# Reworked kernel opening: the first gain vector merged with the input load, a third half-split weight unit, and a new source for the PE warm-up matmuls

A Trainium2 kernel in raw Bass, reviewed for correctness before it was run.

## The reference

~~~python
import jax, jax.numpy as jnp
from jax import lax
import numpy as np
D_MODEL = 2048
BATCH = 1
SEQ = 256
DEPTH = 2
N_MIXERS = 2
EPS = 1e-6
CHUNK = 128
GMLP_WIDTH = D_MODEL
GMLP_GROUP = 128
GMLP_GROUPS = GMLP_WIDTH // GMLP_GROUP
HEAD_DIM = 128
HEADS_PER_GROUP = D_MODEL // 256
DILATION_CONFIGS = ((128, 1), (512, 4), (2048, 16))
N_DIL = len(DILATION_CONFIGS)
ATTN_WIDTH = HEADS_PER_GROUP * HEAD_DIM
QKV_WIDTH = 3 * N_DIL * ATTN_WIDTH
ROT_DIM = HEAD_DIM // 4
ROPE_THETA = 500000.0
FFN_DIM = 5632
CONV_WIDTH = 3
kernel_name = "hybrid_gmlp_dilated_attn_convffn"
def rms_norm(x, g):
    xf = x.astype(jnp.float32)
    y = xf * lax.rsqrt(jnp.mean(xf * xf, axis=-1, keepdims=True) + EPS)
    return (y * g.astype(jnp.float32)).astype(x.dtype)
def layer_norm(x, g, b):
    xf = x.astype(jnp.float32)
    mu = jnp.mean(xf, axis=-1, keepdims=True)
    xc = xf - mu
    var = jnp.mean(xc * xc, axis=-1, keepdims=True)
    y = xc * lax.rsqrt(var + EPS) * g.astype(jnp.float32) + b.astype(jnp.float32)
    return y.astype(x.dtype)
def rotary_tables(seq):
    pos = jnp.arange(seq, dtype=jnp.float32)
    inv = jnp.float32(ROPE_THETA) ** (-jnp.arange(0, ROT_DIM, 2, dtype=jnp.float32) / ROT_DIM)
    ang = pos[:, None] * inv[None, :]
    return jnp.cos(ang), jnp.sin(ang)
def apply_partial_rope(t, cos, sin):
    half = ROT_DIM // 2
    c = cos[None, :, None, None, :].astype(t.dtype)
    s = sin[None, :, None, None, :].astype(t.dtype)
    t1 = t[..., :half]
    t2 = t[..., half:ROT_DIM]
    return jnp.concatenate([t1 * c - t2 * s, t1 * s + t2 * c, t[..., ROT_DIM:]], axis=-1)
def gmlp_chunk_mixer(h, w_in, ln_g, ln_b, w_s, b_s, w_out):
    B, S, _ = h.shape
    z = jax.nn.gelu(h @ w_in)
    u, v = jnp.split(z, 2, axis=-1)
    v = layer_norm(v, ln_g, ln_b)
    vc = v.reshape(B, S // CHUNK, CHUNK, GMLP_GROUPS, GMLP_GROUP)
    causal = jnp.tril(jnp.ones((CHUNK, CHUNK), dtype=bool))
    ws = jnp.where(causal[None], w_s, 0).astype(v.dtype)
    mixed = jnp.einsum('gts,bnsgc->bntgc', ws, vc) + b_s.T[None, None, :, :, None].astype(v.dtype)
    return (u * mixed.reshape(B, S, GMLP_WIDTH)) @ w_out
def dilated_group_attention(q, k, v, window, dilation):
    B, S, H, E = q.shape
    d = dilation
    wb = window // dilation
    L = S // d
    nb = -(-L // wb)
    Lp = nb * wb
    pad_end = ((0, 0), (0, Lp - L), (0, 0), (0, 0), (0, 0))
    pad_front = ((0, 0), (wb, 0), (0, 0), (0, 0), (0, 0))
    def strided(t):
        return jnp.pad(t.reshape(B, L, d, H, E), pad_end)
    def context(t):
        tp = jnp.pad(t, pad_front).reshape(B, nb + 1, wb, d, H, E)
        return jnp.concatenate([tp[:, :-1], tp[:, 1:]], axis=2)
    qb = strided(q).reshape(B, nb, wb, d, H, E)
    kc = context(strided(k))
    vc = context(strided(v))
    s = jnp.einsum('bnqrhe,bnkrhe->bnrhqk', qb, kc).astype(jnp.float32) * (HEAD_DIM ** -0.5)
    qi = jnp.arange(wb)[:, None]
    kj = jnp.arange(2 * wb)[None, :]
    dist = wb + qi - kj
    band = (dist >= 0) & (dist <= wb)
    key_sub = jnp.arange(nb)[:, None] * wb - wb + jnp.arange(2 * wb)[None, :]
    mask = band[None] & (key_sub >= 0)[:, None, :]
    s = jnp.where(mask[None, :, None, None], s, -jnp.inf)
    m = jnp.max(s, axis=-1, keepdims=True)
    p = jnp.exp(s - m)
    den = jnp.sum(p, axis=-1, keepdims=True)
    lse = (m + jnp.log(den))[..., 0]
    o = jnp.einsum('bnrhqk,bnkrhe->bnqrhe', p / den, vc.astype(jnp.float32))
    o = o.reshape(B, Lp, d, H, E)[:, :L].reshape(B, S, H, E)
    lse = jnp.transpose(lse, (0, 1, 4, 2, 3)).reshape(B, Lp, d, H)[:, :L].reshape(B, S, H)
    return o, lse
def dilated_attention_mixer(h, w_qkv, w_o, cos, sin):
    B, S, _ = h.shape
    qkv = (h @ w_qkv).reshape(B, S, 3, N_DIL, HEADS_PER_GROUP, HEAD_DIM)
    q = apply_partial_rope(qkv[:, :, 0], cos, sin)
    k = apply_partial_rope(qkv[:, :, 1], cos, sin)
    v = qkv[:, :, 2]
    outs, lses = [], []
    for g, (window, dilation) in enumerate(DILATION_CONFIGS):
        o_g, l_g = dilated_group_attention(q[:, :, g], k[:, :, g], v[:, :, g], window, dilation)
        outs.append(o_g)
        lses.append(l_g)
    wts = jax.nn.softmax(jnp.stack(lses), axis=0)
    o = jnp.einsum('gbsh,gbshe->bshe', wts, jnp.stack(outs))
    return o.reshape(B, S, ATTN_WIDTH).astype(h.dtype) @ w_o
def conv_ffn(h, w_gate, w_up, conv_w, conv_b, w_down):
    g = h @ w_gate
    g = lax.conv_general_dilated(
        g, conv_w[:, None, :].astype(g.dtype), window_strides=(1,),
        padding=[(CONV_WIDTH - 1, 0)], dimension_numbers=('NWC', 'WIO', 'NWC'),
        feature_group_count=FFN_DIM) + conv_b.astype(g.dtype)
    return (jax.nn.silu(g) * (h @ w_up)) @ w_down
def setup_inputs(seed: int = 0) -> dict:
    key = jax.random.key(seed)
    ks = jax.random.split(key, 24)
    n_a = (DEPTH + 1) // 2
    n_b = DEPTH // 2
    f32 = jnp.float32
    def dense(k, shape, fan_in):
        return jax.random.normal(k, shape, f32) * (fan_in ** -0.5)
    def gain(k, shape):
        return 1.0 + 0.02 * jax.random.normal(k, shape, f32)
    return {
        "x": jax.random.normal(ks[0], (BATCH, SEQ, D_MODEL), f32),
        "a_ln": gain(ks[1], (n_a, D_MODEL)),
        "a_w_in": dense(ks[2], (n_a, D_MODEL, 2 * GMLP_WIDTH), D_MODEL),
        "a_sgu_ln_g": gain(ks[3], (n_a, GMLP_WIDTH)),
        "a_sgu_ln_b": 0.02 * jax.random.normal(ks[4], (n_a, GMLP_WIDTH), f32),
        "a_w_s": dense(ks[5], (n_a, GMLP_GROUPS, CHUNK, CHUNK), CHUNK),
        "a_b_s": gain(ks[6], (n_a, GMLP_GROUPS, CHUNK)),
        "a_w_out": dense(ks[7], (n_a, GMLP_WIDTH, D_MODEL), GMLP_WIDTH),
        "b_ln": gain(ks[8], (n_b, D_MODEL)),
        "b_w_qkv": dense(ks[9], (n_b, D_MODEL, QKV_WIDTH), D_MODEL),
        "b_w_o": dense(ks[10], (n_b, ATTN_WIDTH, D_MODEL), ATTN_WIDTH),
        "ffn_ln": gain(ks[11], (DEPTH, D_MODEL)),
        "ffn_w_gate": dense(ks[12], (DEPTH, D_MODEL, FFN_DIM), D_MODEL),
        "ffn_w_up": dense(ks[13], (DEPTH, D_MODEL, FFN_DIM), D_MODEL),
        "ffn_conv_w": dense(ks[14], (DEPTH, CONV_WIDTH, FFN_DIM), CONV_WIDTH),
        "ffn_conv_b": 0.02 * jax.random.normal(ks[15], (DEPTH, FFN_DIM), f32),
        "ffn_w_down": dense(ks[16], (DEPTH, FFN_DIM, D_MODEL), FFN_DIM),
        "final_ln": gain(ks[17], (D_MODEL,)),
    }
def reference(x, a_ln, a_w_in, a_sgu_ln_g, a_sgu_ln_b, a_w_s, a_b_s, a_w_out,
              b_ln, b_w_qkv, b_w_o, ffn_ln, ffn_w_gate, ffn_w_up, ffn_conv_w,
              ffn_conv_b, ffn_w_down, final_ln):
    cos, sin = rotary_tables(x.shape[1])
    h = x
    for i in range(DEPTH):
        j = i // N_MIXERS
        if i % N_MIXERS == 0:
            h = h + gmlp_chunk_mixer(rms_norm(h, a_ln[j]), a_w_in[j], a_sgu_ln_g[j],
                                     a_sgu_ln_b[j], a_w_s[j], a_b_s[j], a_w_out[j])
        else:
            h = h + dilated_attention_mixer(rms_norm(h, b_ln[j]), b_w_qkv[j], b_w_o[j], cos, sin)
        h = h + conv_ffn(rms_norm(h, ffn_ln[i]), ffn_w_gate[i], ffn_w_up[i],
                         ffn_conv_w[i], ffn_conv_b[i], ffn_w_down[i])
    return rms_norm(h, final_ln)
_drawn_inputs = setup_inputs
def setup_inputs(seed=0):
    import zlib
    import numpy as np
    out = dict(_drawn_inputs(seed))
    spreads = {}
    factors = {'a_ln': 3.035,
     'a_sgu_ln_g': 7.091,
     'a_sgu_ln_b': 6.998,
     'a_b_s': 4.583,
     'b_ln': 8.0,
     'ffn_ln': 3.277,
     'ffn_conv_b': 4.669,
     'final_ln': 2.82}
    for name, (base, spread) in spreads.items():
        noise = np.random.default_rng([zlib.crc32(name.encode()), seed]).standard_normal(out[name].shape)
        drawn = base * np.exp(spread * noise) if base else spread * noise
        out[name] = __import__('jax').numpy.asarray(drawn.astype(out[name].dtype))
    for name, factor in factors.items():
        out[name] = (out[name] * factor).astype(out[name].dtype)
    return out
~~~

## The kernel before

This version passed the check below.

Parts that the change does not touch are left out, as marked.

~~~python
from contextlib import ExitStack
import numpy as np
import concourse.bass as bass
from concourse import mybir
F32 = mybir.dt.float32
F32R = mybir.dt.float32r
BF16 = mybir.dt.bfloat16
U16 = mybir.dt.uint16
ACT = mybir.ActivationFunctionType
ALU = mybir.AluOpType
AX_X = mybir.AxisListType.X
P = 128
S = 256
D = 2048
KT = D // P
FFN = 5632
FB = FFN // P
HEADS = 8
GROUPS = 3
E = 128
CHUNK = 128
EPS = 1e-6
ROT = E // 4
HALF = ROT // 2
THETA = 500000.0
DILATIONS = ((128, 1), (512, 4), (2048, 16))
MASKED = -1e30
UT = 8
RING = 4
AHEAD = 2
UC = UT * P
U_V = 0
U_U = U_V + KT * KT // UT
U_AO = U_U + KT * KT // UT
U_F0 = U_AO + KT * KT // UT
U_D0 = U_F0 + 2 * FB * KT // UT
U_QKV = U_D0 + KT * FB // UT
V_TILES = 4
V_BLOCKS = HEADS * GROUPS // V_TILES
V_UNITS = V_TILES * KT // UT
V_FIRST = V_BLOCKS - 2
QK_BLOCKS = 2 * GROUPS * HEADS // V_TILES
U_HEADS = U_QKV + V_FIRST * V_UNITS
HEAD_STEPS = (QK_BLOCKS + 2) * V_UNITS
U_VLAST = U_HEADS + QK_BLOCKS * V_UNITS
U_WO = U_HEADS + HEAD_STEPS
U_F1 = U_WO + KT * HEADS // UT
U_D1 = U_F1 + 2 * FB * KT // UT
UNITS = U_D1 + KT * FB // UT
P_AO = 0
P_F0 = P_AO + KT // 2
P_D0 = P_F0
P_QKV = P_D0 + KT // 2
P_WO = P_QKV
P_F1 = P_WO + KT // 2
P_D1 = P_F1
X_LOADS = KT // 2
BESIDE = 2
ABREAST = 3
HALVED = 2
SQUARED_EARLY = {4: 0, 5: 1, 8: 2, 10: 3}
SQUARED_AT = {10: (4, 5), 11: (6, 7)}
COLS = 4 * P
BLOCKS = D // COLS
BLOCK_UNITS = KT * 4 // UT
V_ORDER = [(c, n) for n in range(BESIDE) for c in range(ABREAST)] + \
    [(c, n) for c in range(ABREAST) for n in range(BESIDE, BLOCK_UNITS)] + \
    [(c, n) for c in range(ABREAST, BLOCKS) for n in range(BLOCK_UNITS)]
V_DONE = [1 + max(u for u, (b, _) in enumerate(V_ORDER) if b == c) for c in range(BLOCKS)]
X_UNITS = [V_ORDER.index((0, n)) for n in range(BLOCK_UNITS)]
OPENING = X_UNITS[-1] + 1
SKEW = 32
LINE = 256
LAST_UNITS = FB * 4 // UT
ENDING = RING
MIX_AT = {12: 0, 16: 1, 21: 2, 28: 3}
U_GATE_AT = (16, 19, 25, 32)
U_CUT_AT = (17, 21, 26, 32)
U_SET_AT = (21, 25, 30, 36)
AO_SPLIT = ((0, range(6)), (1, range(4)), (0, range(6, 8)), (1, range(4, 8)), (2, range(8)), (3, range(8)))
AO_ORDER = [(c, n) for c, ns in AO_SPLIT for n in ns]
AO_DONE = [1 + max(u for u, (b, _) in enumerate(AO_ORDER) if b == c) for c in range(BLOCKS)]
R_U = 0
R_AO = R_U + BLOCKS
R_D0 = R_AO + BLOCKS
R_QK = R_D0 + BLOCKS
ROW_TURNS = 4 * 16
SET_AFTER = 4
H_CUT_AT = (9, 4, 4, 4)
H_TURN_AT = (11, 6, 6, 6)
H_SET_AT = (20, 18, 18, 18)
F_UNITS = 4 * KT // UT
F_BLOCKS = 2 * FB // 4
F_ORDER = [(0, n) for n in range(6)] + [(1, 0), (1, 1), (0, 6), (0, 7)] + [(1, n) for n in range(2, F_UNITS)]
F_MEAN_AT = 9
F_CUTS = 2 * F_BLOCKS
F_TURNS = 4 * 16
LEAD = F_UNITS + AHEAD + RING
FIRST_TURNS_AT = {4: (0, 0), 5: (0, 1), 6: (1, 0), 7: (1, 1)}
TURNS_AT = {2: (0, 0), 3: (0, 1), 5: (1, 0), 6: (1, 1)}
BY_DMA = HEADS - 2
SCORED_AT = [24 * (n // 2) + (23, 35)[n % 2] for n in range(HEADS - 1)] + [103]
ATTEND_AT = [SCORED_AT[n] + 14 for n in range(BY_DMA - 1)] + [106]
QR_AT = [24 * (n // 2) + (15, 23)[n % 2] for n in range(HEADS)]
VS_AT = [SCORED_AT[n] + 6 for n in range(BY_DMA)] + [106]
P_TURNS = 4 * 16
LOW_LATER = 3
C_BLN = 0
C_FLN = KT
C_CONV = 3 * KT
VECS = C_CONV + 2 * 4 * FB
GAINS = {1: C_FLN, 2: C_BLN, 3: C_FLN + KT}
NORM_PAIRS = KT // 2
# ... lines 114 to 121 left out
SC = 2 * Q0
def by_parity(ap):
    return ap.rearrange("p (i r) -> p r i", r=2)
def pieces(ap):
    return ap.rearrange("p (r q i) -> p r q i", r=2, q=2)
def woven(ap):
    return ap.rearrange("p (a b) -> p b a", a=2)
def parities(ap):
    return ap.rearrange("p (r i) -> p r i", r=2)
def trunk(nc, w_stream, x_t, gain_d, vecs_d, ln_row, ws_t, bs_t, mask_d, rope_d, fin_row, out):
    with ExitStack() as ctx:
        def sb(name, shape, dt=F32):
            return ctx.enter_context(nc.sbuf_tensor(name, shape, dt))
        def sem(name):
            return ctx.enter_context(nc.semaphore(name))
        row = 2 * S * 4
        sb("lead", [P, (-(-(-nc.sbuf_base // 64) * 64) % row) // 4])
        raw = [sb(f"raw{i}", [P, UC]) for i in range(RING)]
        w_hi = [sb(f"w_hi{i}", [P, UC + LINE // 4], F32R) for i in range(RING)]
        w_lo = [sb(f"w_lo{i}", [P, UC + LINE // 4], F32R) for i in range(RING)]
        h = sb("h", [P, KT, S])
        x_at = nc.sbuf_base + SKEW
        arena_at = x_at + KT * row
        arena_bytes = FB * row + LINE
        sb("moving", [P, (KT + FB) * 2 * S + (SKEW + LINE) // 4])
        X = nc.alloc_sbuf_tensor_at("X", [P, KT, 2 * S], F32R, offset=x_at)
        assert x_at % row == SKEW and arena_at % row == SKEW
        vecs = sb("vecs", [P, VECS])
        gain = sb("gain", [P, KT])
        tok_std = sb("tok_std", [P, 2])
        tok_rinv = sb("tok_rinv", [P, 2])
        v_rows = sb("v_rows", [P, 2, BLOCKS])
        v_sum = sb("v_sum", [P, 2])
        v_shift = sb("v_shift", [P, 2])
        v_squares = sb("v_squares", [P, 2, 2])
        v_var = sb("v_var", [P, 2])
        v_std = sb("v_std", [P, 2])
        v_rinv = sb("v_rinv", [P, 2])
# ... lines 160 to 163 left out
        sq = sums[:, 1, :].rearrange("p (a b) -> p a b", a=2)
        mean_w = sb("mean_w", [P, P])
        eps = sb("eps", [P, 1])
        hc = sb("hc", [P, 2, S])
# ... lines 168 to 178 left out
        rope = sb("rope", [P, 2, 4, HALF])
        def place(name, at, shape, dt=F32):
            assert at + int(np.prod(shape[1:])) * 4 <= arena_bytes
            return nc.alloc_sbuf_tensor_at(name, shape, dt, offset=arena_at + at)
        hid = place("hid", 0, [P, FB, 2 * S], F32R)
        BLK = S * 4
        V = place("V", 0, [P, 2, D])
        U = place("U", KT * BLK, [P, 2, D])
        GX = place("GX", 2 * KT * BLK, [P, KT, 2 * S], F32R)
        at = 4 * KT * BLK
        WS = place("WS", at, [P, KT, P])
        row_feats = [place(f"row_feats{i}", at + (8 + 4 * i) * BLK, [P, 4, S]) for i in range(2)]
        v_junk = place("v_junk", 2 * KT * BLK, [P, D // 2])
        ln_gain = place("ln_gain", 3 * KT * BLK, [P, D])
        ln_bias = place("ln_bias", 3 * KT * BLK + D * 4, [P, D])
        warm_r = place("warm_r", 2 * KT * BLK, [P, 2 * S], F32R)
        warm_b = place("warm_b", 2 * KT * BLK + 2 * BLK, [P, 2 * S], BF16)
        OX = place("OX", 0, [P, HEADS, 2 * S], F32R)
        at = HEADS * 2 * BLK
        QK = [place(f"QK{i}", at + i * 6 * BLK, [P, GROUPS, 2, S]) for i in range(2)]
        at += 12 * BLK
        VA = place("VA", at, [P, 2, HEADS * GROUPS * E])
        at += 2 * HEADS * GROUPS * E * 4
        qk_rows = place("qk_rows", at, [P, 2, COLS])
        at += 4 * BLK
        sm = place("sm", at, [P, SC])
        pt = [place(f"pt{i}", at + (1 + i) * SC * 4, [P, 2, S]) for i in range(2)]
        p_hi = [place(f"p_hi{i}", at + (1 + i) * SC * 4 + 2 * BLK, [P, 2, S], F32R) for i in range(2)]
        mask = place("mask", at + 3 * SC * 4, [P, SC])
        at += 4 * SC * 4
        down_feats = [nc.alloc_sbuf_tensor_at(f"down_feats{i}", [P, 4, S], F32, offset=x_at + (12 + 2 * i) * row)
                      for i in range(2)]
        nmax = place("nmax", at, [P, 2])
# ... lines 212 to 214 left out
        QR = [place(f"QR{i}", at + i * 4 * BLK, [P, 2, 2 * S], F32R) for i in range(2)]
# ... lines 216 to 218 left out
        VS = [place(f"VS{i}", at + i * 2 * BLK, [P, 2, 2, E], F32R) for i in range(2)]
        Z = nc.alloc_sbuf_tensor_at("Z", [P, 2, D], F32, offset=x_at)
# ... lines 221 to 223 left out
        acc = [ctx.enter_context(nc.psum_tensor(f"acc{i}", [P, 2, 2 * S], F32)) for i in range(2)]
        sc_ps = ctx.enter_context(nc.psum_tensor("sc_ps", [P, 3, 512], F32))
        sc_flat = sc_ps[:, :, :].rearrange("p b c -> p (b c)")
        misc = ctx.enter_context(nc.psum_tensor("misc", [P, 512], F32))
        v_acc = [acc[0], acc[1], sc_ps, acc[1]]
        mix_banks = [[sc_ps[:, 0, :], sc_ps[:, 1, :]], [sc_ps[:, 2, :], misc[:, :]]]
        out_ps = [sc_ps[:, 2, 0:S], misc[:, 0:S]]
        score_parts = ((0, Q0, 0), (Q0, SC, Q0))
        raw_landed = [sem(f"raw_landed{i}") for i in range(RING)]
        raw_half = [sem(f"raw_half{i}") for i in range(HALVED)]
        hi_half = sem("hi_half")
        lo_half = sem("lo_half")
        gain_landed = sem("gain_landed")
        vecs_landed = sem("vecs_landed")
        ln_landed = sem("ln_landed")
        x_landed = [sem(f"x_landed{i}") for i in range(X_LOADS)]
        ws_landed = sem("ws_landed")
        bs_landed = sem("bs_landed")
        mask_landed = sem("mask_landed")
        rope_landed = sem("rope_landed")
        out_written = sem("out_written")
        hi_ready = sem("hi_ready")
        lo_ready = sem("lo_ready")
        units_done = sem("units_done")
        warm_set = sem("warm_set")
        cleared = sem("cleared")
        ident_set = sem("ident_set")
        ws_masked = sem("ws_masked")
# ... lines 252 to 379 left out
        def turned_of(t, g):
            return p_turns[:, t, P * (2 * g - 1):2 * P * g]
        def token_runs(tile):
            return tile[:, :, :].rearrange("p t (n q) -> p t n q", n=2)
        def sm_plane(r):
# ... lines 385 to 391 left out
        def vec(c):
            return vecs[:, c:c + 1]
        def placed(tiles, slot, u, a=0, b=UC):
            turned = u < U_WO or u >= U_F1
            at = SKEW // 4 if turned else 0
# ... lines 397 to 399 left out
        def pair_tiles(u):
            i = X_UNITS.index(u)
            return 2 * i, 2 * i + 1
        def first_v(h_):
            return VA[:, :, E * GROUPS * h_:E * (GROUPS * h_ + 1)]
        block = ctx.enter_context(nc.Block())
        @block.sync
        def _(sp):
            def load(u, q, slot):
                sp.dma_start(raw[slot][:, :], w_stream[u, :, :]).then_inc(raw_landed[slot], 16)
            def load_x(i):
                sp.dma_start(h[:, 2 * i:2 * i + 2, :], x_t[:, 2 * i:2 * i + 2, :]).then_inc(x_landed[i], 16)
            for u in range(RING):
                if u in X_UNITS:
                    load_x(X_UNITS.index(u))
                if u < HALVED:
                    sp.dma_start(raw[u][:, 0:UC // 2], w_stream[u, :, 0:UC // 2]).then_inc(raw_half[u], 16)
                    sp.dma_start(raw[u][:, UC // 2:UC], w_stream[u, :, UC // 2:UC]).then_inc(raw_landed[u], 16)
                else:
                    load(u, 0, u)
            for u in range(RING, OPENING):
                if u in X_UNITS:
                    load_x(X_UNITS.index(u))
                sp.wait_ge(lo_ready, u + 1 - RING)
                load(u, u // RING, u % RING)
            sp.dma_start(vecs[:, :], vecs_d).then_inc(vecs_landed, 16)
            def next_unit(u):
                sp.wait_ge(lo_ready, u + 1 - RING)
                load(u, None, u % RING)
            def loads(first, last):
                with sp.Fori(first // RING, last // RING) as q:
                    for slot in range(RING):
                        sp.wait_ge(lo_ready, RING * q + (slot + 1 - RING))
                        load(RING * q + slot, q, slot)
            def turn_planes(layer, b, p, r):
                sp.wait_ge(f_cut, F_CUTS * layer + 2 * b + r + 1)
                if b > 0:
                    sp.wait_ge(gu_set, 4 * b + (4 * F_BLOCKS * layer + 2 * p - 2))
                for t in range(2):
                    a = 2 * P * p
                    sp.dma_start(f_turned[p][r][:, :, P * t:P * (t + 1)],
                                 turned_planes[r][:, t, a:a + 2 * P].rearrange("p (g f) -> p g f", g=2),
                                 transpose=True).then_inc(f_landed[layer][p], 16)
            def turn_head(h_, r):
                sp.wait_ge(p_cut, 2 * h_ + r + 1)
                wait_pos(sp, p_set, 2 * h_)
                for t in range(2):
                    sp.dma_start(p_landing[r][:, t, :].rearrange("p (n q) -> p n q", n=4),
                                 p_planes[:, r, 2 * S * t:2 * S * (t + 1)].rearrange("p (n q) -> p n q", n=4),
                                 transpose=True).then_inc(p_landed[h_ % 2], 16)
            def turn_rows(n, r):
                sp.wait_ge(row_cut, 2 * n + r + 1)
                wait_pos(sp, row_set, 2 * n)
                for t in range(2):
                    sp.dma_start(row_planes[r][:, :, P * t:P * (t + 1)],
                                 turned_planes[r][:, t, :].rearrange("p (g f) -> p g f", g=4),
                                 transpose=True).then_inc(row_landed, 16)
            def loads_and_turns(at, turns):
                for n, u in turns:
# ... lines 459 to 502 left out
            def store(t, half):
                cols = slice(D // 2 * half, D // 2 * (half + 1))
                sp.dma_start(out[P * t:P * (t + 1), cols], Z[:, t, cols]).then_inc(out_written, 16)
            for t in range(2):
                for half in range(2):
                    sp.wait_ge(y_out_dve[t], half + 1)
                    sp.wait_ge(y_out_act[t], half + 1)
                    store(t, half)
            sp.wait_ge(out_written, 4 * 16)
        @block.gpsimd
        def _(pool):
            nc.gpsimd.memset(mean_w[:, :], 1.0 / D).then_inc(cleared, 1)
            nc.gpsimd.memset(eps[:, :], EPS).then_inc(cleared, 1)
            nc.gpsimd.memset(gu[:, :, 0:2], 0.0).then_inc(cleared, 1)
            nc.gpsimd.memset(ident[:, :], 0.0).then_inc(cleared, 1)
            pool.wait_ge(cleared, 4)
            nc.gpsimd.affine_select(out=ident[:, :], in_=ident[:, :], compare_op=ALU.not_equal, fill=1.0,
                                    base=0, pattern=[[-1, P]], channel_multiplier=1).then_inc(ident_set, 1)
            def norm_sums(n, pairs):
                pool.wait_ge(ms_ready, n)
                if n == 2:
                    pool.wait_ge(f_cut, F_CUTS)
                if n == 3:
                    pool.wait_ge(attended, BY_DMA)
                nc.gpsimd.memset(ssum[:, :], 0.0).then_inc(ss_clear, 1)
                pool.wait_ge(ss_clear, n + 1)
                with pool.Fori(0, pairs) as i:
                    pool.wait_ge(squared, pairs * (n - 1) + 1 + i)
                    pool.wait_ge(ss_added, pairs * n + i)
                    nc.gpsimd.tensor_tensor(ssum[:, :], ssum[:, :], sq[:, :, :].rearrange("p a b -> p (a b)"),
                                            ALU.add).then_inc(ss_added, 1)
                pool.wait_ge(ss_added, pairs * (n + 1))
                nc.gpsimd.tensor_tensor(ssum[:, 0:S], ssum[:, 0:S], ssum[:, S:2 * S], ALU.add).then_inc(ss_folded, 1)
            nc.gpsimd.memset(ssum[:, :], 0.0).then_inc(ss_clear, 1)
            pool.wait_ge(ss_clear, 1)
            pool.wait_ge(units_done, U_V + OPENING + 1)
            pool.dma_start(WS[:, :, :], ws_t).then_inc(ws_landed, 16)
            pool.wait_ge(units_done, U_V + OPENING + 5)
            pool.dma_start(ws_bias[:, :], bs_t).then_inc(bs_landed, 16)
            pool.wait_ge(units_done, U_V + 2 * BLOCK_UNITS + 3)
            pool.dma_start(ln_gain[:, :], ln_row[0:1, :].partition_broadcast(P)).then_inc(ln_landed, 16)
            pool.wait_ge(units_done, U_V + 3 * BLOCK_UNITS)
            pool.dma_start(ln_bias[:, :], ln_row[1:2, :].partition_broadcast(P)).then_inc(ln_landed, 16)
            pool.wait_ge(ws_landed, 16)
            nc.gpsimd.affine_select(out=WS[:, :, :], in_=WS[:, :, :], compare_op=ALU.is_ge, fill=0.0,
                                    base=0, pattern=[[0, KT], [1, P]], channel_multiplier=-1).then_inc(ws_masked, 1)
            norm_sums(1, KT // 2)
            norm_sums(2, KT // 2)
            pool.wait_ge(units_done, U_QKV)
            pool.dma_start(rope[:, :, :], rope_d).then_inc(rope_landed, 16)
            pool.dma_start(mask[:, :], mask_d).then_inc(mask_landed, 16)
            pool.wait_ge(p_set, 2 * BY_DMA)
            nc.gpsimd.memset(gu[:, :, 0:2], 0.0).then_inc(cleared, 1)
            norm_sums(3, KT // 2)
            pool.wait_ge(units_done, U_D1)
            pool.dma_start(fin_gain[:, :], fin_row.partition_broadcast(P)).then_inc(fin_landed, 16)
        @block.scalar
        def _(act):
            def split_step(first, s, rounds=0):
# ... lines 562 to 564 left out
                wait_pos(act, units_done, RING * rounds + (c + 1 - RING))
                nc.scalar.activation(placed(w_hi, slot, exact(c, rounds)), raw[slot][:, :], ACT.Copy).then_inc(hi_ready, 1)
            def settled():
                act.wait_ge(vecs_landed, 16)
# ... lines 569 to 612 left out
            def h_turn(c, n):
# ... lines 614 to 618 left out
                act.dma_start(turned_planes[r][:, t, P * k:P * (k + 1)], planes[:, r, k, P * t:P * (t + 1)],
                              transpose=True).then_inc(h_turned[c], 16)
            def y_square(c, t):
                n = 2 * c + t
# ... lines 623 to 663 left out
                    first = isinstance(i, int) and b == 0
                    if first and k == 1:
                        token_root(1 + 2 * layer)
                    if k == (2 if first else 0):
                        f_evac(layer, u0, b, i)
                    if not isinstance(i, int) or b > 0:
                        f_stage(layer, 4 * i + (2 * b - 2 + k // 4), k % 4)
            def token_root(n):
                act.wait_ge(ms_ready, n + 1)
                act.wait_ge(cleared, 4)
                nc.scalar.activation(tok_std[:, :], misc[:, S:S + 2], ACT.Sqrt, bias=eps[:, :]).then_inc(tok_rms, 1)
            def ffn(layer, u0, ud, pd):
                for s in range(4, F_UNITS):
                    split_step(u0, s)
                    if layer == 0:
                        block_norm(1, P_AO, BLOCKS - 1, s)
                for b in range(2):
                    f_block(layer, u0, b)
                with act.Fori(1, F_BLOCKS // 2) as i:
# ... lines 683 to 700 left out
                    c = s // LAST_UNITS
                    k = s % LAST_UNITS - H_TURN_AT[c]
                    if 0 <= k < 8:
                        h_turn(c, 2 * k)
                        h_turn(c, 2 * k + 1)
                nc.scalar.activation(std[:, 0:1], eps[:, :], ACT.Sqrt).then_inc(rms_ready, 1)
                for t in range(2):
                    y_square(BLOCKS - 1, t)
                    y_out(t)
            act.dma_start(gain[:, :], gain_d).then_inc(gain_landed, 16)
            act.wait_ge(cleared, 4)
            nc.scalar.activation(std[:, 0:1], eps[:, :], ACT.Copy).then_inc(rms_ready, 1)
            act.wait_ge(gain_landed, 16)
            def x_high(kt):
                act.wait_ge(x_landed[kt // 2], 16)
                nc.scalar.activation(X[:, kt, 0:S], h[:, kt, :], ACT.Copy, scale=gain[:, kt:kt + 1]).then_inc(x_hi, 1)
            def x_square(i):
                wait_pos(act, ss_added, i - 1)
                nc.scalar.activation((tsum, hc)[i % 2][:, :, :], h[:, pair_of(i), :], ACT.Square).then_inc(x_squared, 1)
            x_high(0)
            for u in range(HALVED):
                act.wait_ge(raw_half[u], 16)
                nc.scalar.activation(placed(w_hi, u, u, 0, UC // 2), raw[u][:, 0:UC // 2], ACT.Copy).then_inc(hi_half, 1)
                if u == 0:
                    x_high(1)
                act.wait_ge(raw_landed[u], 16)
                nc.scalar.activation(placed(w_hi, u, u, UC // 2, UC), raw[u][:, UC // 2:UC], ACT.Copy).then_inc(hi_ready, 1)
            for u in range(HALVED, OPENING):
                if u in X_UNITS:
                    for kt in pair_tiles(u):
                        x_high(kt)
                split_step(U_V, u - AHEAD)
                if u in SQUARED_EARLY:
                    x_square(SQUARED_EARLY[u])
            for s in range(OPENING - AHEAD, BLOCKS * BLOCK_UNITS + 4):
                split_step(U_V, s)
                for i in SQUARED_AT.get(s, ()):
                    x_square(i)
                if s == BLOCK_UNITS + 5:
                    act.wait_ge(ms_ready, 1)
                    act.wait_ge(cleared, 4)
                    nc.scalar.activation(tok_std[:, :], misc[:, S:S + 2], ACT.Sqrt, bias=eps[:, :]).then_inc(tok_rms, 1)
                if s == BLOCK_UNITS + 6:
                    v_evac(0, 0)
                    v_evac(0, 1)
                for c in range(1, BLOCKS):
                    if s in (V_DONE[c], V_DONE[c] + 1):
                        v_evac(c, s - V_DONE[c])
                if s == BLOCKS * BLOCK_UNITS + 3:
                    v_square(0)
            for k in range(4, KT * KT // UT + 4):
                split_step(U_U, k)
                if k < 7:
                    v_square(k - 3)
                if k == 8:
                    act.wait_ge(v_var_ready, 1)
                    act.wait_ge(cleared, 4)
                    nc.scalar.activation(v_std[:, :], v_var[:, :], ACT.Sqrt, bias=eps[:, :], scale=1.0 / D)\
                        .then_inc(v_std_ready, 1)
                if k % BLOCK_UNITS == 0:
                    u_evac(k // BLOCK_UNITS - 1)
                for c in range(BLOCKS - 1):
                    if k == U_SET_AT[c] + 1:
                        gx_high(c)
            for s in range(4, BLOCKS * BLOCK_UNITS + 4):
                split_step(U_AO, s)
# ... lines 767 to 861 left out
        def _(dve):
# ... lines 863 to 869 left out
            def x_low(n, pr):
                for b in range(2):
# ... lines 872 to 875 left out
                    nc.vector.scalar_tensor_tensor(to, source, vecs[:, one(GAINS[n] + 2 * pr + b)], high,
                                                   ALU.mult, ALU.subtract).then_inc(x_ready, 1)
            def add_to_h(blocks_, source, done, summed, halves):
                dve.wait_ge(units_done, done)
                to = tsum[:, 0:source.shape[1], :]
                nc.vector.tensor_tensor(to, h[:, blocks_, :], source[:, :, 0:S], ALU.add).then_inc(half_added, 1)
                dve.wait_ge(half_added, halves + 1)
                nc.vector.tensor_tensor(h[:, blocks_, :], to, source[:, :, S:2 * S], ALU.add).then_inc(pair_summed, 1)
            def residual(n, pair, pr, s, done):
# ... lines 885 to 946 left out
                        token_inverse(1 + 2 * layer)
                    at = k - (3 if first else 1)
                    if at in (0, 1):
                        f_cut_plane(layer, b, i, at)
            def token_inverse(n):
                dve.wait_ge(tok_rms, n + 1)
                nc.vector.reciprocal(tok_rinv[:, :], tok_std[:, :]).then_inc(tok_rinv_ready, 1)
            def ffn(layer, u0, ud, pd):
                if layer:
                    dve.wait_ge(cleared, 5)
                for s in range(4, F_UNITS):
                    split_step(u0, s)
                    if layer == 0:
                        product_rows(1, R_AO + BLOCKS - 1, P_AO, BLOCKS - 1, U_F0, s)
                for b in range(2):
                    f_block(layer, u0, b)
                with dve.Fori(1, F_BLOCKS // 2) as i:
                    for b in range(2):
                        f_block(layer, u0, b, i)
# ... lines 966 to 1022 left out
                        dve.wait_ge(y_squared, 2 * (BLOCKS - 1))
                        nc.vector.reduce_sum(y_part[:, :], y_rows[:, :, 0:BLOCKS - 1], AX_X).then_inc(y_parted, 1)
                        dve.wait_ge(y_parted, 1)
                        nc.vector.tensor_scalar(y_bias[:, :], y_part[:, :], 1.0 / D, EPS, ALU.mult, ALU.add)\
                            .then_inc(y_biased, 1)
                for t in range(2):
                    y_add(BLOCKS - 1, t)
                    y_out(t)
            nc.vector.memset(conv[:, :], 0.0).then_inc(hid_ready, 1)
            nc.vector.memset(warm_r[:, :].bitcast(F32), 0.0).then_inc(warm_set, 1)
            nc.vector.memset(warm_b[:, :], 0.0).then_inc(warm_set, 1)
            dve.wait_ge(gain_landed, 16)
            def first_low(kt):
                dve.wait_ge(x_hi, kt + 1)
                nc.vector.scalar_tensor_tensor(X[:, kt, S:2 * S], h[:, kt, :], gain[:, kt:kt + 1], X[:, kt, 0:S],
                                               ALU.mult, ALU.subtract).then_inc(x_ready, 1)
            def add_square(i):
                dve.wait_ge(x_squared, i + 1)
                dve.wait_ge(ss_clear, 1)
                wait_pos(dve, ss_added, i)
                source = (tsum, hc)[i % 2]
                nc.vector.tensor_tensor(ssum[:, :], ssum[:, :], source[:, :, :].rearrange("p a b -> p (a b)"),
                                        ALU.add).then_inc(ss_added, 1)
            first_low(0)
            for u in range(HALVED):
                dve.wait_ge(hi_half, u + 1)
                nc.vector.tensor_tensor(placed(w_lo, u, u, 0, UC // 2), raw[u][:, 0:UC // 2], placed(w_hi, u, u, 0, UC // 2),
# ... lines 1050 to 1053 left out
                nc.vector.tensor_tensor(placed(w_lo, u, u, UC // 2, UC), raw[u][:, UC // 2:UC],
                                        placed(w_hi, u, u, UC // 2, UC), ALU.subtract).then_inc(lo_ready, 1)
            for u in range(HALVED, OPENING):
                if u in X_UNITS:
# ... lines 1058 to 1184 left out
            def max_scores(h_):
                for t, (a, b, _) in enumerate(score_parts):
                    dve.wait_ge(masked, 2 * h_ + t + 1)
                    nc.vector.reduce_max(nmax[:, t:t + 1], sm[:, a:b], AX_X, negate=True).then_inc(maxed, 1)
            def normalize(h_):
                dve.wait_ge(exped, 2 * h_ + 2)
# ... lines 1191 to 1269 left out
        def _(pe):
# ... lines 1271 to 1285 left out
            def token_unit(u, slot, banks, moving, k0, k_tiles, needs=None, kind=None):
                kind = u if kind is None else kind
                pe.wait_ge(lo_ready, u + 1)
                for j in range(2):
# ... lines 1290 to 1294 left out
                    for t in range(2):
                        bank = banks[:, t, :]
                        xh, xl = moving[:, kt, P * t:P * (t + 1)], moving[:, kt, S + P * t:S + P * (t + 1)]
                        nc.tensor.matmul(bank, xh, hi, start=(kt == 0), stop=False)
                        nc.tensor.matmul(bank, xl, hi, start=False, stop=False)
                        op = nc.tensor.matmul(bank, xh, lo, start=False, stop=(kt == k_tiles - 1))
                op.then_inc(units_done, 1)
            def first_unit(u):
                for j in range(2):
                    hi = woven(placed(w_hi, u, u, COLS * j, COLS * (j + 1)))
                    lo = woven(placed(w_lo, u, u, COLS * j, COLS * (j + 1)))
                    halves = [(acc[u][:, t, :], X[:, j, P * t:P * (t + 1)], X[:, j, S + P * t:S + P * (t + 1)])
                              for t in range(2)]
                    pe.wait_ge((hi_half, hi_ready)[j], u + 1)
                    pe.wait_ge(x_hi, j + 1)
                    for bank, xh, xl in halves:
                        nc.tensor.matmul(bank, xh, hi, start=(j == 0), stop=False)
                    pe.wait_ge(x_ready, j + 1)
                    for bank, xh, xl in halves:
                        nc.tensor.matmul(bank, xl, hi, start=False, stop=False)
                    pe.wait_ge((lo_half, lo_ready)[j], u + 1)
                    for bank, xh, xl in halves:
                        op = nc.tensor.matmul(bank, xh, lo, start=False, stop=False)
                op.then_inc(units_done, 1)
            def two_pairs(u, pair, moving, k_tiles, needs=None, after=None):
# ... lines 1320 to 1386 left out
            def first_down():
                hid_made_to(0, FB - 5)
                for c in range(BLOCKS):
                    if c < 2:
                        pe.wait_ge(f_evacuated, 2 * (F_BLOCKS - 1 + c))
                    else:
                        pe.wait_ge(row_cut, 2 * (R_D0 + c - 1))
                    for n in range(LAST_UNITS):
                        def needs(kt, c=c):
                            if c == 0 and kt >= FB - 4:
                                hid_made_to(0, kt)
                        u = U_D0 + LAST_UNITS * c + n
                        token_unit(u, u % RING, acc[c % 2], hid, 2 * n, FB, needs)
            pe.wait_ge(warm_set, 2)
            for n, (tile, cols) in enumerate(((warm_r, 512),) * 8):
                nc.tensor.matmul(acc[1][:, 1, 0:cols], tile[:, 0:P], tile[:, 0:cols], start=True, stop=True)
            pe.wait_ge(cleared, 4)
            pe.wait_ge(ident_set, 1)
            for u, (c, n) in enumerate(V_ORDER):
                if c == ABREAST and n == 0:
                    pe.wait_ge(v_gelued, 4)
                if u < HALVED:
                    first_unit(u)
                else:
                    token_unit(U_V + u, u % RING, v_acc[c], X, 2 * n, KT, normed_ready(0) if c == 0 else None)
                if u == BLOCK_UNITS + 4:
                    token_mean_square(0, lambda t: ssum[:, P * t:P * (t + 1)])
# ... lines 1414 to 1558 left out
def stream(a_w_in, a_w_out, b_w_qkv, b_w_o, gate, up, down):
# ... lines 1560 to 1574 left out
    return np.concatenate([weave(units[:U_WO]), units[U_WO:U_F1], weave(units[U_F1:])])
def columns(v):
    return v.reshape(-1, P).T
def rope_table():
# ... lines 1579 to 1582 left out
def mask_table():
    out = []
    for qt in range(2):
        for window, dilation in DILATIONS:
            for keys in [np.arange(r, S, 2) for r in range(2) if dilation % 2 or r == qt]:
                dist = np.arange(qt, S, 2)[:, None] - keys[None, :]
                seen = (dist >= 0) & (dist <= window) & (dist % dilation == 0)
                out.append(np.where(seen, np.float32(0), np.float32(MASKED)))
    return np.concatenate([out[4 * qt + n] for qt in range(2) for n in (0, 2, 1, 3)], 1).astype(np.float32)
def kernel(x, a_ln, a_w_in, a_sgu_ln_g, a_sgu_ln_b, a_w_s, a_b_s, a_w_out, b_ln, b_w_qkv, b_w_o,
           ffn_ln, ffn_w_gate, ffn_w_up, ffn_conv_w, ffn_conv_b, ffn_w_down, final_ln):
    import concourse.bacc as bacc
    from concourse.bass_utils import run_bass_kernel_spmd
    f = np.asarray
    conv = [columns(v) for layer in range(2) for v in (*f(ffn_conv_w)[layer], f(ffn_conv_b)[layer])]
    arrays = {
        "w_stream": stream(f(a_w_in)[0], f(a_w_out)[0], f(b_w_qkv)[0], f(b_w_o)[0],
                           f(ffn_w_gate), f(ffn_w_up), f(ffn_w_down)),
        "x_t": f(x)[0].T.reshape(KT, P, S).transpose(1, 0, 2),
        "gain_d": columns(f(a_ln)[0]),
        "vecs_d": np.concatenate([columns(f(v)) for v in (b_ln[0], ffn_ln[0], ffn_ln[1])] + conv, 1),
        "ln_row": np.stack([f(a_sgu_ln_g)[0], f(a_sgu_ln_b)[0]]),
        "ws_t": f(a_w_s)[0].transpose(2, 0, 1),
        "bs_t": f(a_b_s)[0].T,
        "mask_d": mask_table(),
        "rope_d": rope_table(),
        "fin_row": f(final_ln).reshape(1, -1),
    }
    nc = bacc.Bacc("TRN2", target_bir_lowering=False, num_devices=1)
    arrays = {name: np.ascontiguousarray(a) for name, a in arrays.items()}
    args = [nc.dram_tensor(name, a.shape, F32, kind="ExternalInput").ap() for name, a in arrays.items()]
    out = nc.dram_tensor("out", (S, D), F32, kind="ExternalOutput").ap()
    trunk(nc, *args, out)
    r = run_bass_kernel_spmd(nc, [arrays], core_ids=[0])
    return np.asarray(r.results[0]["out"]).reshape(1, S, D)
~~~

## The change

The change shortens the time before the first useful matmul. The first layer's gain now arrives in the same DMA as the first two input tiles. The first half of weight unit 0 is issued from the scalar queue in parallel with the sync queue, and three opening units instead of two are split into halves. The PE warm-up reads the constant `mean_w`, which GpSimd sets first, so the separate zeroed warm-up tiles and their memsets go away.

~~~diff
--- before.py
+++ after.py
@@ -56,9 +56,9 @@
 P_D1 = P_F1
 X_LOADS = KT // 2
 BESIDE = 2
 ABREAST = 3
-HALVED = 2
+HALVED = 3
 SQUARED_EARLY = {4: 0, 5: 1, 8: 2, 10: 3}
 SQUARED_AT = {10: (4, 5), 11: (6, 7)}
 COLS = 4 * P
 BLOCKS = D // COLS
@@ -127,28 +127,29 @@
 def woven(ap):
     return ap.rearrange("p (a b) -> p b a", a=2)
 def parities(ap):
     return ap.rearrange("p (r i) -> p r i", r=2)
-def trunk(nc, w_stream, x_t, gain_d, vecs_d, ln_row, ws_t, bs_t, mask_d, rope_d, fin_row, out):
+def trunk(nc, w_stream, x_t, vecs_d, ln_row, ws_t, bs_t, mask_d, rope_d, fin_row, out):
     with ExitStack() as ctx:
         def sb(name, shape, dt=F32):
             return ctx.enter_context(nc.sbuf_tensor(name, shape, dt))
         def sem(name):
             return ctx.enter_context(nc.semaphore(name))
         row = 2 * S * 4
-        sb("lead", [P, (-(-(-nc.sbuf_base // 64) * 64) % row) // 4])
+        sb("lead", [P, ((-(-(-nc.sbuf_base // 64) * 64) - KT * 4) % row) // 4])
+        gain_h = sb("gain_h", [P, KT + KT * S])
+        gain = gain_h[:, 0:KT]
+        h = gain_h[:, KT:KT + KT * S].rearrange("p (k s) -> p k s", k=KT)
         raw = [sb(f"raw{i}", [P, UC]) for i in range(RING)]
         w_hi = [sb(f"w_hi{i}", [P, UC + LINE // 4], F32R) for i in range(RING)]
         w_lo = [sb(f"w_lo{i}", [P, UC + LINE // 4], F32R) for i in range(RING)]
-        h = sb("h", [P, KT, S])
         x_at = nc.sbuf_base + SKEW
         arena_at = x_at + KT * row
         arena_bytes = FB * row + LINE
         sb("moving", [P, (KT + FB) * 2 * S + (SKEW + LINE) // 4])
         X = nc.alloc_sbuf_tensor_at("X", [P, KT, 2 * S], F32R, offset=x_at)
         assert x_at % row == SKEW and arena_at % row == SKEW
         vecs = sb("vecs", [P, VECS])
-        gain = sb("gain", [P, KT])
         tok_std = sb("tok_std", [P, 2])
         tok_rinv = sb("tok_rinv", [P, 2])
         v_rows = sb("v_rows", [P, 2, BLOCKS])
         v_sum = sb("v_sum", [P, 2])
@@ -190,10 +191,8 @@
         row_feats = [place(f"row_feats{i}", at + (8 + 4 * i) * BLK, [P, 4, S]) for i in range(2)]
         v_junk = place("v_junk", 2 * KT * BLK, [P, D // 2])
         ln_gain = place("ln_gain", 3 * KT * BLK, [P, D])
         ln_bias = place("ln_bias", 3 * KT * BLK + D * 4, [P, D])
-        warm_r = place("warm_r", 2 * KT * BLK, [P, 2 * S], F32R)
-        warm_b = place("warm_b", 2 * KT * BLK + 2 * BLK, [P, 2 * S], BF16)
         OX = place("OX", 0, [P, HEADS, 2 * S], F32R)
         at = HEADS * 2 * BLK
         QK = [place(f"QK{i}", at + i * 6 * BLK, [P, GROUPS, 2, S]) for i in range(2)]
         at += 12 * BLK
@@ -232,9 +231,8 @@
         raw_landed = [sem(f"raw_landed{i}") for i in range(RING)]
         raw_half = [sem(f"raw_half{i}") for i in range(HALVED)]
         hi_half = sem("hi_half")
         lo_half = sem("lo_half")
-        gain_landed = sem("gain_landed")
         vecs_landed = sem("vecs_landed")
         ln_landed = sem("ln_landed")
         x_landed = [sem(f"x_landed{i}") for i in range(X_LOADS)]
         ws_landed = sem("ws_landed")
@@ -407,14 +405,17 @@
         def _(sp):
             def load(u, q, slot):
                 sp.dma_start(raw[slot][:, :], w_stream[u, :, :]).then_inc(raw_landed[slot], 16)
             def load_x(i):
-                sp.dma_start(h[:, 2 * i:2 * i + 2, :], x_t[:, 2 * i:2 * i + 2, :]).then_inc(x_landed[i], 16)
+                at = KT + 2 * S * i
+                sp.dma_start(gain_h[:, at:at + 2 * S], x_t[:, at:at + 2 * S]).then_inc(x_landed[i], 16)
+            sp.dma_start(gain_h[:, 0:KT + 2 * S], x_t[:, 0:KT + 2 * S]).then_inc(x_landed[0], 16)
             for u in range(RING):
-                if u in X_UNITS:
+                if u in X_UNITS[1:]:
                     load_x(X_UNITS.index(u))
                 if u < HALVED:
-                    sp.dma_start(raw[u][:, 0:UC // 2], w_stream[u, :, 0:UC // 2]).then_inc(raw_half[u], 16)
+                    if u > 0:
+                        sp.dma_start(raw[u][:, 0:UC // 2], w_stream[u, :, 0:UC // 2]).then_inc(raw_half[u], 16)
                     sp.dma_start(raw[u][:, UC // 2:UC], w_stream[u, :, UC // 2:UC]).then_inc(raw_landed[u], 16)
                 else:
                     load(u, 0, u)
             for u in range(RING, OPENING):
@@ -510,13 +511,13 @@
                     store(t, half)
             sp.wait_ge(out_written, 4 * 16)
         @block.gpsimd
         def _(pool):
-            nc.gpsimd.memset(mean_w[:, :], 1.0 / D).then_inc(cleared, 1)
+            nc.gpsimd.memset(mean_w[:, :], 1.0 / D).then_inc(warm_set, 1)
             nc.gpsimd.memset(eps[:, :], EPS).then_inc(cleared, 1)
             nc.gpsimd.memset(gu[:, :, 0:2], 0.0).then_inc(cleared, 1)
             nc.gpsimd.memset(ident[:, :], 0.0).then_inc(cleared, 1)
-            pool.wait_ge(cleared, 4)
+            pool.wait_ge(cleared, 3)
             nc.gpsimd.affine_select(out=ident[:, :], in_=ident[:, :], compare_op=ALU.not_equal, fill=1.0,
                                     base=0, pattern=[[-1, P]], channel_multiplier=1).then_inc(ident_set, 1)
             def norm_sums(n, pairs):
                 pool.wait_ge(ms_ready, n)
@@ -669,9 +670,9 @@
                     if not isinstance(i, int) or b > 0:
                         f_stage(layer, 4 * i + (2 * b - 2 + k // 4), k % 4)
             def token_root(n):
                 act.wait_ge(ms_ready, n + 1)
-                act.wait_ge(cleared, 4)
+                act.wait_ge(cleared, 3)
                 nc.scalar.activation(tok_std[:, :], misc[:, S:S + 2], ACT.Sqrt, bias=eps[:, :]).then_inc(tok_rms, 1)
             def ffn(layer, u0, ud, pd):
                 for s in range(4, F_UNITS):
                     split_step(u0, s)
@@ -706,12 +707,11 @@
                 nc.scalar.activation(std[:, 0:1], eps[:, :], ACT.Sqrt).then_inc(rms_ready, 1)
                 for t in range(2):
                     y_square(BLOCKS - 1, t)
                     y_out(t)
-            act.dma_start(gain[:, :], gain_d).then_inc(gain_landed, 16)
-            act.wait_ge(cleared, 4)
+            act.dma_start(raw[0][:, 0:UC // 2], w_stream[0, :, 0:UC // 2]).then_inc(raw_half[0], 16)
+            act.wait_ge(cleared, 3)
             nc.scalar.activation(std[:, 0:1], eps[:, :], ACT.Copy).then_inc(rms_ready, 1)
-            act.wait_ge(gain_landed, 16)
             def x_high(kt):
                 act.wait_ge(x_landed[kt // 2], 16)
                 nc.scalar.activation(X[:, kt, 0:S], h[:, kt, :], ACT.Copy, scale=gain[:, kt:kt + 1]).then_inc(x_hi, 1)
             def x_square(i):
@@ -737,9 +737,9 @@
                 for i in SQUARED_AT.get(s, ()):
                     x_square(i)
                 if s == BLOCK_UNITS + 5:
                     act.wait_ge(ms_ready, 1)
-                    act.wait_ge(cleared, 4)
+                    act.wait_ge(cleared, 3)
                     nc.scalar.activation(tok_std[:, :], misc[:, S:S + 2], ACT.Sqrt, bias=eps[:, :]).then_inc(tok_rms, 1)
                 if s == BLOCK_UNITS + 6:
                     v_evac(0, 0)
                     v_evac(0, 1)
@@ -753,9 +753,9 @@
                 if k < 7:
                     v_square(k - 3)
                 if k == 8:
                     act.wait_ge(v_var_ready, 1)
-                    act.wait_ge(cleared, 4)
+                    act.wait_ge(cleared, 3)
                     nc.scalar.activation(v_std[:, :], v_var[:, :], ACT.Sqrt, bias=eps[:, :], scale=1.0 / D)\
                         .then_inc(v_std_ready, 1)
                 if k % BLOCK_UNITS == 0:
                     u_evac(k // BLOCK_UNITS - 1)
@@ -952,9 +952,9 @@
                 dve.wait_ge(tok_rms, n + 1)
                 nc.vector.reciprocal(tok_rinv[:, :], tok_std[:, :]).then_inc(tok_rinv_ready, 1)
             def ffn(layer, u0, ud, pd):
                 if layer:
-                    dve.wait_ge(cleared, 5)
+                    dve.wait_ge(cleared, 4)
                 for s in range(4, F_UNITS):
                     split_step(u0, s)
                     if layer == 0:
                         product_rows(1, R_AO + BLOCKS - 1, P_AO, BLOCKS - 1, U_F0, s)
@@ -1028,11 +1028,8 @@
                 for t in range(2):
                     y_add(BLOCKS - 1, t)
                     y_out(t)
             nc.vector.memset(conv[:, :], 0.0).then_inc(hid_ready, 1)
-            nc.vector.memset(warm_r[:, :].bitcast(F32), 0.0).then_inc(warm_set, 1)
-            nc.vector.memset(warm_b[:, :], 0.0).then_inc(warm_set, 1)
-            dve.wait_ge(gain_landed, 16)
             def first_low(kt):
                 dve.wait_ge(x_hi, kt + 1)
                 nc.vector.scalar_tensor_tensor(X[:, kt, S:2 * S], h[:, kt, :], gain[:, kt:kt + 1], X[:, kt, 0:S],
                                                ALU.mult, ALU.subtract).then_inc(x_ready, 1)
@@ -1302,9 +1299,9 @@
             def first_unit(u):
                 for j in range(2):
                     hi = woven(placed(w_hi, u, u, COLS * j, COLS * (j + 1)))
                     lo = woven(placed(w_lo, u, u, COLS * j, COLS * (j + 1)))
-                    halves = [(acc[u][:, t, :], X[:, j, P * t:P * (t + 1)], X[:, j, S + P * t:S + P * (t + 1)])
+                    halves = [(v_acc[u][:, t, :], X[:, j, P * t:P * (t + 1)], X[:, j, S + P * t:S + P * (t + 1)])
                               for t in range(2)]
                     pe.wait_ge((hi_half, hi_ready)[j], u + 1)
                     pe.wait_ge(x_hi, j + 1)
                     for bank, xh, xl in halves:
@@ -1396,12 +1393,12 @@
                             if c == 0 and kt >= FB - 4:
                                 hid_made_to(0, kt)
                         u = U_D0 + LAST_UNITS * c + n
                         token_unit(u, u % RING, acc[c % 2], hid, 2 * n, FB, needs)
-            pe.wait_ge(warm_set, 2)
-            for n, (tile, cols) in enumerate(((warm_r, 512),) * 8):
-                nc.tensor.matmul(acc[1][:, 1, 0:cols], tile[:, 0:P], tile[:, 0:cols], start=True, stop=True)
-            pe.wait_ge(cleared, 4)
+            pe.wait_ge(warm_set, 1)
+            for n in range(9):
+                nc.tensor.matmul(acc[1][:, 1, 0:P], mean_w[:, :], mean_w[:, :], start=True, stop=True)
+            pe.wait_ge(cleared, 3)
             pe.wait_ge(ident_set, 1)
             for u, (c, n) in enumerate(V_ORDER):
                 if c == ABREAST and n == 0:
                     pe.wait_ge(v_gelued, 4)
@@ -1597,10 +1594,9 @@
     conv = [columns(v) for layer in range(2) for v in (*f(ffn_conv_w)[layer], f(ffn_conv_b)[layer])]
     arrays = {
         "w_stream": stream(f(a_w_in)[0], f(a_w_out)[0], f(b_w_qkv)[0], f(b_w_o)[0],
                            f(ffn_w_gate), f(ffn_w_up), f(ffn_w_down)),
-        "x_t": f(x)[0].T.reshape(KT, P, S).transpose(1, 0, 2),
-        "gain_d": columns(f(a_ln)[0]),
+        "x_t": np.concatenate([columns(f(a_ln)[0]), f(x)[0].T.reshape(KT, P, S).transpose(1, 0, 2).reshape(P, KT * S)], 1),
         "vecs_d": np.concatenate([columns(f(v)) for v in (b_ln[0], ffn_ln[0], ffn_ln[1])] + conv, 1),
         "ln_row": np.stack([f(a_sgu_ln_g)[0], f(a_sgu_ln_b)[0]]),
         "ws_t": f(a_w_s)[0].transpose(2, 0, 1),
         "bs_t": f(a_b_s)[0].T,
~~~

## The check

The check is the build for the chip, then a run in the instruction-level simulator with its race detector on. The run must end, and the outputs must be finite and agree with the reference within bounds. The ways it can end:

A. it passes
B. a data race: two accesses to the same memory (SBUF, PSUM or DRAM) that nothing orders, a PSUM bank conflict among them
C. a semaphore race: a wait that different increments can meet, or an increment or clear that is not ordered with a wait and can change what the wait sees
D. deadlock or hang: instructions wait on each other for ever, whether the build finds the cycle, the simulator stops, or the run times out
E. NaN or inf turns up in an output or on the way
F. wrong values: finite, but they differ from the reference by more than the check allows
G. a read of memory that was never written or still holds another tile's data, or an access out of bounds
H. the build refuses the kernel: no space, an operand or instruction that the hardware rules do not allow, or a check of the builder such as low-precision accumulation
I. the chip stops the program with an error

## The review, before the run

**Third halved unit.** `V_ORDER` begins (0,0), (1,0), (2,0), (0,1), so units 0, 1 and 2 all have n = 0 and use X tiles 0 and 1. That is what `first_unit` hard-codes with `X[:, j, ...]`. `acc` has only two entries, but the code now indexes `v_acc[u]`, and `v_acc[2]` is `sc_ps`, whose first two banks unit 2 used before. `start=(j == 0)` opens each bank once, and n = 1 continues with start false.

**Hand-over counts.**
- ACT gives three `hi_half` and three `hi_ready` over `range(HALVED)`, then continues at `split_step(U_V, 1)`, which is unit 3. No unit is skipped or done twice.
- `SQUARED_EARLY` starts at 4, and the next X unit is 3, so both stay inside `range(3, OPENING)`.
- The visible DVE code uses the same ranges.
- `raw_landed[2]` still receives exactly 16 for its first trip, now from the second half. `raw_half` grew to three.

**raw[0] from two queues.** SP writes the second half and ACT writes the first. The columns are disjoint and each half has its own semaphore. The SP reload of slot 0 waits `lo_ready >= 1`. That follows DVE's two subtractions, which follow ACT's waits on `raw_half[0]` and `raw_landed[0]`. The DMAs into `raw[0]` never share a semaphore count in flight.

**Merged gain and h.** The first DMA covers columns 0 to 528, which is the gain plus h tiles 0 and 1. `load_x(i)` covers 16 + 512i onward, so the ranges are disjoint. `X_UNITS` is [0, 3, 6..11], and `X_UNITS[1:]` prevents a second increment of `x_landed[0]`. ACT waits `x_landed[0]` in `x_high(0)` before any gain read. DVE reads gain only after `dve.wait_ge(x_hi, kt + 1)`, so dropping `gain_landed` leaves both readers ordered. The host array concatenates [128,16] and [128,4096] in the same column order. The `trunk` parameters lose `gain_d` in the same position as the dictionary.

**Addresses.** The lead now ends at -64 mod 2048. `gain_h` takes 64 + 16384 bytes, so h starts at 0 mod 2048 and `raw` begins at 0. `raw` adds 16384 and the two split rings add 34816, both multiples of 2048, so `x_at % row == SKEW` holds. If the old lead was at least 64 bytes, `x_at` does not move and later tensors shift down by 64 bytes, which keeps 32-byte alignment. If the old lead was zero, the new one is 1984 bytes and space could matter. h is now a sliced, rearranged view, but its partition step is the row of `gain_h`. That meets the partition rule in the Trainium skill's "SBUF — State Buffer" page. Dynamic indexing of a view already occurs with `w_stream[u, :, :]`.

**`cleared` renumbering.** The `mean_w` memset moved to `warm_set`, leaving three early increments (eps, gu, ident) and a fourth from the later gu memset. Every visible wait moved from 4 to 3 or from 5 to 4. A stale 4 in left-out code would wait for the gu memset after the attention heads and could deadlock. None is shown.

**Warm-up.** PE waits `warm_set >= 1`, and `mean_w` is fully written by GpSimd, so nothing uninitialised is read. The nine fp32 matmuls write `acc[1][:, 1, 0:P]` on the same in-order engine as unit 1. Unit 1's start matmul overwrites the full bank. The Trainium skill's "PSUM — Partial Sum Buffer" page says such a matmul clears the bank's bits and overwrites, so warm-up values cannot leak. Later `mean_w` use on PE stays behind the same wait.

**Numerics.** The products, splits and accumulation terms are unchanged.

The place deserving least trust is the renumbering of `cleared`, because it depends on every wait having been found. The new lead size comes next.

Chances: A 87%, B 3%, C 1%, D 3%, E 0.5%, F 1.5%, G 1%, H 2.5%, I 0.5%.

Forecast: A.

## The result

The version passed the check. It also gave the right result on a Trainium2 chip.

## An earlier try

An earlier version of this change read memory that it had not written, or went out of bounds:

~~~text
RuntimeError: Attempt to read data for sbuf tensor h (id: 8) accessed memory that's potentially conflicting with
  - gain_and_pair_49 (line 142, 
~~~

From that version to this one:

~~~diff
--- before.py
+++ after.py
@@ -130,22 +130,21 @@
     return ap.rearrange("p (r i) -> p r i", r=2)
 def trunk(nc, w_stream, x_t, vecs_d, ln_row, ws_t, bs_t, mask_d, rope_d, fin_row, out):
     with ExitStack() as ctx:
         def sb(name, shape, dt=F32):
             return ctx.enter_context(nc.sbuf_tensor(name, shape, dt))
         def sem(name):
             return ctx.enter_context(nc.semaphore(name))
         row = 2 * S * 4
         sb("lead", [P, ((-(-(-nc.sbuf_base // 64) * 64) - KT * 4) % row) // 4])
-        gain_at = nc.sbuf_base
-        gain = sb("gain", [P, KT])
-        h = sb("h", [P, KT, S])
-        gain_and_pair = nc.alloc_sbuf_tensor_at("gain_and_pair", [P, KT + 2 * S], F32, offset=gain_at)
+        gain_h = sb("gain_h", [P, KT + KT * S])
+        gain = gain_h[:, 0:KT]
+        h = gain_h[:, KT:KT + KT * S].rearrange("p (k s) -> p k s", k=KT)
         raw = [sb(f"raw{i}", [P, UC]) for i in range(RING)]
         w_hi = [sb(f"w_hi{i}", [P, UC + LINE // 4], F32R) for i in range(RING)]
         w_lo = [sb(f"w_lo{i}", [P, UC + LINE // 4], F32R) for i in range(RING)]
         x_at = nc.sbuf_base + SKEW
         arena_at = x_at + KT * row
         arena_bytes = FB * row + LINE
         sb("moving", [P, (KT + FB) * 2 * S + (SKEW + LINE) // 4])
         X = nc.alloc_sbuf_tensor_at("X", [P, KT, 2 * S], F32R, offset=x_at)
         assert x_at % row == SKEW and arena_at % row == SKEW
@@ -402,20 +401,20 @@
         def first_v(h_):
             return VA[:, :, E * GROUPS * h_:E * (GROUPS * h_ + 1)]
         block = ctx.enter_context(nc.Block())
         @block.sync
         def _(sp):
             def load(u, q, slot):
                 sp.dma_start(raw[slot][:, :], w_stream[u, :, :]).then_inc(raw_landed[slot], 16)
             def load_x(i):
                 at = KT + 2 * S * i
-                sp.dma_start(h[:, pair_of(i), :].rearrange("p k s -> p (k s)"), x_t[:, at:at + 2 * S]).then_inc(x_landed[i], 16)
-            sp.dma_start(gain_and_pair[:, :], x_t[:, 0:KT + 2 * S]).then_inc(x_landed[0], 16)
+                sp.dma_start(gain_h[:, at:at + 2 * S], x_t[:, at:at + 2 * S]).then_inc(x_landed[i], 16)
+            sp.dma_start(gain_h[:, 0:KT + 2 * S], x_t[:, 0:KT + 2 * S]).then_inc(x_landed[0], 16)
             for u in range(RING):
                 if u in X_UNITS[1:]:
                     load_x(X_UNITS.index(u))
                 if u < HALVED:
                     if u > 0:
                         sp.dma_start(raw[u][:, 0:UC // 2], w_stream[u, :, 0:UC // 2]).then_inc(raw_half[u], 16)
                     sp.dma_start(raw[u][:, UC // 2:UC], w_stream[u, :, UC // 2:UC]).then_inc(raw_landed[u], 16)
                 else:
                     load(u, 0, u)
~~~

## Which parts matter

Each of these was run through the same check:

- the change without its part at lines 236 to 514 (from `gain_landed = sem("gain_landed")`) of the kernel before: was refused by the build ("IndexError: too many indices for AP: access pattern is 2-dimensional, but 3 were indexed /   line 1609, in kernel: trunk(nc, *args, out) /   line 405, in trunk: @block.sync")

## Why

The version passed the check and gave the right result on the chip.

**One tensor for the gain and h.** The earlier try decides this place. It kept `gain` and `h` as separate tensors and laid a third over them, `gain_and_pair = nc.alloc_sbuf_tensor_at(...)`, as the destination of the first DMA. The simulator refused a read of `h` as "potentially conflicting with" `gain_and_pair_49`. The printed message is cut off and does not name the reading instruction. The bytes had been written under one tensor and were read under another.

The passing version allocates `gain_h = sb("gain_h", [P, KT + KT * S])` and makes `gain` and `h` views of it. Both loads write `gain_h` itself, so writer and readers name the same tensor. Overlays as such are not refused: the arena of `place(...)` tensors is full of them.

**Layout and loader together.** The host array is now two-dimensional, `[128, 16 + 4096]`. Without the part at lines 236 to 514, the old `x_t[:, 2 * i:2 * i + 2, :]` met that array and the build stopped with "access pattern is 2-dimensional, but 3 were indexed". That run shows the loader must change with the layout. It ended before any semaphore in that part was exercised.

The columns agree: the first DMA takes 0 to 527, and `load_x(1)` starts at 16 + 512 = 528. `if u in X_UNITS[1:]` keeps tiles 0 and 1 from being loaded twice.

**Gain without its own semaphore.** `x_high` waits `act.wait_ge(x_landed[kt // 2], 16)`. Its first call, for `kt` 0, waits on the DMA that also carries the gain. DVE reads the gain after `dve.wait_ge(x_hi, kt + 1)`, which ACT raises after that wait. If the gain had stayed in a DMA of its own, dropping `gain_landed` would have left its readers unordered (not run).

**Third halved unit.** The first three entries of `V_ORDER` are (0,0), (1,0), (2,0), so all use X tiles 0 and 1, as `first_unit` assumes. `HALVED = 4` would have taken in (0,1), which needs tiles 2 and 3 (not run). `acc` has two entries, so unit 2 needs `v_acc[u]`, which gives `sc_ps`; the old `acc[u]` would have been an index error (not run).

**raw[0] from two queues.** ACT issues columns 0 to 511 on `raw_half[0]`, and SP issues the rest on `raw_landed[0]`. ACT waits for each half separately. SP reloads slot 0 with unit 4 after `lo_ready` reaches 1, which DVE raises with the second subtraction of unit 0.

**Renumbered `cleared`.** The `mean_w` memset now raises `warm_set`, leaving three early increments and one late. The visible waits went from 4 to 3 and from 5 to 4. The late increment comes after `pool.wait_ge(p_set, 2 * BY_DMA)`, in the attention part. PE's `cleared` wait stands before the first weight unit, so a 4 left there would wait on work that needs PE to go on. A 5 left in `ffn` could never be met. Neither was run.

**Warm-up.** PE waits `warm_set >= 1` before reading `mean_w`, and the old wait of 2 would not be met by the one increment (not run). The nine products land in `acc[1][:, 1, 0:P]`, and unit 1 opens that bank with `start=(j == 0)`, so they are overwritten.

The evidence does not show how large the old lead was, whether the opening became faster, or that each of these waits is needed. Uses of `h` and `gain` in the lines left out are covered only by the passing check and the chip run.

## On a chip

A simulator pass leaves open how the real DMA and engine timing falls; here a Trainium2 run is reported right, so that is answered for the case run. The two halves of unit 0 come from the SP and ACT queues, which the Trainium skill's "DMA: Bandwidth & Descriptors" page says share the same 16 engines, with nothing ordering DMAs across them, and ACT waits for the full count of 16 on each half's own semaphore. Other timings and the hoped-for speed are not shown.

## The review in hindsight

The forecast was right. The deciding steps were counts: three increments against `cleared` waits of 3, a fourth against the wait of 4, and `V_ORDER` beginning "(0,0), (1,0), (2,0), (0,1)", which makes unit 2 fit `first_unit`. Following the gain from `x_landed[0]` to ACT and through `x_hi` to DVE closed the removal of `gain_landed`. The address sums for the lead also hold.

There is one real gap. The merged tensor was judged by column ranges and by partition step: "its partition step is the row of `gain_h`". The review did not ask under which tensor the bytes are written and read, and the earlier try failed on that question. In the version reviewed the answer was visible: both DMAs write `gain_h`, and `h` and `gain` are slices of it.

The place named for least trust, the `cleared` renumbering, was reasonable. No run above tests it apart from the pass itself and the chip run.

## What to carry to other kernels

When one DMA is made to fill two neighbouring tensors, allocate one tensor and take views of it; the earlier try with a third tensor laid over both was refused at a read even though the views version passes. When a host array changes its shape, check every index into it on the loader's side in the same change, since a half-applied change stopped the build here. When a load loses its own semaphore, trace each reader to the wait that now covers the merged load, as `x_landed[0]` and `x_hi` do here.
